# Norm statistics summed on the PE, gate-weight loads moved to the Pool queue behind a data fence, conv-state output from SBUF, full-height selector tiles

A Trainium2 kernel in Tile, reviewed for correctness before it was run.

## The reference

~~~python
import math
import jax, jax.numpy as jnp
from jax import lax
import numpy as np
D_MODEL = 2048
BATCH = 1
SEQ = 256
DEPTH = 2
DEC_BATCH = 8
DEC_SEQ = 1
PAST_LEN = 2048
PAGE_SIZE = 128
D_MIX = D_MODEL
M_HEADS = 4
M_DV = D_MIX // (2 * M_HEADS)
M_DK = M_DV // 2
G_HEADS = 8
G_DK = D_MIX // (2 * G_HEADS)
G_DV = G_DK
CONV_W = 4
G_CONV_CH = G_HEADS * (2 * G_DK + G_DV)
X_HEADS = 4
X_DH = 128
N_MEM = 256
D_FF = -(-8 * D_MODEL // (3 * 256)) * 256
CHUNK = 64
GATE_CAP = 15.0
EPS = 1e-6
SPLIT_SIZES = (M_HEADS * M_DK, M_HEADS * M_DK, M_HEADS * M_DV, M_HEADS * M_DV, M_HEADS, M_HEADS,
               G_HEADS * G_DK, G_HEADS * G_DK, G_HEADS * G_DV, G_HEADS * G_DV, G_HEADS, G_HEADS)
N_IN = sum(SPLIT_SIZES)
SPLIT_IDX = tuple(int(s) for s in np.cumsum(SPLIT_SIZES)[:-1])
kernel_name = 'hybrid_mlstm_gdn_memory_decoder_step'
def rmsnorm(x, g):
    xf = x.astype(jnp.float32)
    y = xf * lax.rsqrt(jnp.mean(xf * xf, axis=-1, keepdims=True) + EPS)
    return (y * g.astype(jnp.float32)).astype(x.dtype)
def l2norm(x):
    return x * lax.rsqrt(jnp.sum(x * x, axis=-1, keepdims=True) + EPS)
def softcap(x, cap):
    return cap * jnp.tanh(x / cap)
def to_chunks(a, L):
    B, T = a.shape[0], a.shape[1]
    return jnp.moveaxis(a.reshape((B, T // L, L) + a.shape[2:]), 1, 0)
def from_chunks(a):
    a = jnp.moveaxis(a, 0, 1)
    return a.reshape((a.shape[0], a.shape[1] * a.shape[2]) + a.shape[3:])
def causal_conv(x, buf, w):
    T = x.shape[1]
    xp = jnp.concatenate([buf.astype(x.dtype), x], axis=1)
    y = xp[:, 0:T] * w[0]
    for j in range(1, CONV_W):
        y = y + xp[:, j:j + T] * w[j]
    return jax.nn.silu(y), xp[:, -(CONV_W - 1):]
def mlstm_chunkwise(q, k, v, i_pre, logf, C0, n0, m0):
    L = math.gcd(q.shape[1], CHUNK)
    causal = jnp.tril(jnp.ones((L, L), dtype=bool))
    def step(carry, xs):
        C, n, m = carry
        qc, kc, vc, ic, fc = xs
        b = jnp.cumsum(fc, axis=1)
        D = b[:, :, None, :] - b[:, None, :, :] + ic[:, None, :, :]
        D = jnp.where(causal[None, :, :, None], D, -jnp.inf)
        inter = b + m[:, None, :]
        m_t = jnp.maximum(inter, jnp.max(D, axis=2))
        Wts = jnp.exp(D - m_t[:, :, None, :]) * jnp.einsum('bthd,bshd->btsh', qc, kc)
        a = jnp.exp(inter - m_t)
        num = a[..., None] * jnp.einsum('bthd,bhde->bthe', qc, C) + jnp.einsum('btsh,bshe->bthe', Wts, vc)
        nq = a * jnp.einsum('bthd,bhd->bth', qc, n) + jnp.sum(Wts, axis=2)
        h = num / jnp.maximum(jnp.abs(nq), jnp.exp(-m_t))[..., None]
        m_new = m_t[:, -1]
        decay = jnp.exp(b[:, -1] + m - m_new)
        w_s = jnp.exp(b[:, -1:, :] - b + ic - m_new[:, None, :])
        C_new = decay[..., None, None] * C + jnp.einsum('bsh,bshd,bshe->bhde', w_s, kc, vc)
        n_new = decay[..., None] * n + jnp.einsum('bsh,bshd->bhd', w_s, kc)
        return (C_new, n_new, m_new), h
    xs = (to_chunks(q, L), to_chunks(k, L), to_chunks(v, L), to_chunks(i_pre, L), to_chunks(logf, L))
    (C, n, m), h = lax.scan(step, (C0, n0, m0), xs)
    return from_chunks(h), C, n, m
def gdn_chunked(q, k, v, log_a, beta, S0):
    L = math.gcd(q.shape[1], CHUNK)
    incl = jnp.tril(jnp.ones((L, L), dtype=bool))
    strict = jnp.tril(jnp.ones((L, L), dtype=bool), -1)
    def step(S, xs):
        qc, kc, vc, gc, bc = xs
        g = jnp.cumsum(gc, axis=1)
        G = g[:, :, None, :] - g[:, None, :, :]
        decay_ts = jnp.exp(jnp.where(incl[None, :, :, None], G, -jnp.inf))
        kk = jnp.einsum('bthd,bshd->btsh', kc, kc)
        A = jnp.where(strict[None, :, :, None], decay_ts * kk * bc[:, None, :, :], 0.0)
        eg = jnp.exp(g)
        rhs = vc - eg[..., None] * jnp.einsum('bthd,bhde->bthe', kc, S)
        U = lax.linalg.triangular_solve(jnp.transpose(A, (0, 3, 1, 2)), jnp.transpose(rhs, (0, 2, 1, 3)),
                                        left_side=True, lower=True, unit_diagonal=True)
        wu = bc[..., None] * jnp.transpose(U, (0, 2, 1, 3))
        qk = jnp.einsum('bthd,bshd->btsh', qc, kc) * decay_ts
        o = eg[..., None] * jnp.einsum('bthd,bhde->bthe', qc, S) + jnp.einsum('btsh,bshe->bthe', qk, wu)
        wend = jnp.exp(g[:, -1:, :] - g)
        S_new = jnp.exp(g[:, -1])[..., None, None] * S + jnp.einsum('bsh,bshd,bshe->bhde', wend, kc, wu)
        return S_new, o
    xs = (to_chunks(q, L), to_chunks(k, L), to_chunks(v, L), to_chunks(log_a, L), to_chunks(beta, L))
    S, o = lax.scan(step, S0, xs)
    return from_chunks(o), S
def parallel_mixer(h, w_in, b_i, b_f, m_norm, conv_w, A_log, dt_bias, g_norm, w_out, C0, n0, m0, S0, conv0):
    f32 = jnp.float32
    B, T, _ = h.shape
    proj = h @ w_in
    mq, mk, mv, mo, mi, mf, gq, gk, gv, gz, ga, gb = jnp.split(proj, SPLIT_IDX, axis=-1)
    q = mq.reshape(B, T, M_HEADS, M_DK).astype(f32)
    k = mk.reshape(B, T, M_HEADS, M_DK).astype(f32) * (M_DK ** -0.5)
    v = mv.reshape(B, T, M_HEADS, M_DV).astype(f32)
    i_pre = softcap(mi.astype(f32) + b_i.astype(f32), GATE_CAP)
    logf = jax.nn.log_sigmoid(softcap(mf.astype(f32) + b_f.astype(f32), GATE_CAP))
    hm, C, n, m = mlstm_chunkwise(q, k, v, i_pre, logf, C0.astype(f32), n0.astype(f32), m0.astype(f32))
    hm = rmsnorm(hm, m_norm) * jax.nn.sigmoid(mo.reshape(B, T, M_HEADS, M_DV).astype(f32))
    qkv, conv_new = causal_conv(jnp.concatenate([gq, gk, gv], axis=-1), conv0, conv_w)
    cq, ck, cv = jnp.split(qkv, [G_HEADS * G_DK, 2 * G_HEADS * G_DK], axis=-1)
    q2 = l2norm(cq.reshape(B, T, G_HEADS, G_DK).astype(f32)) * (G_DK ** -0.5)
    k2 = l2norm(ck.reshape(B, T, G_HEADS, G_DK).astype(f32))
    v2 = cv.reshape(B, T, G_HEADS, G_DV).astype(f32)
    log_a = -jnp.exp(A_log.astype(f32)) * jax.nn.softplus(ga.astype(f32) + dt_bias.astype(f32))
    beta = jax.nn.sigmoid(gb.astype(f32))
    o, S = gdn_chunked(q2, k2, v2, log_a, beta, S0.astype(f32))
    o = rmsnorm(o, g_norm) * jax.nn.silu(gz.reshape(B, T, G_HEADS, G_DV).astype(f32))
    mixed = jnp.concatenate([hm.reshape(B, T, -1), o.reshape(B, T, -1)], axis=-1).astype(h.dtype)
    return mixed @ w_out, (C, n, m, S, conv_new)
def mem_kv(mem, g_mem, wk, wv):
    B = mem.shape[0]
    mh = rmsnorm(mem, g_mem)
    return ((mh @ wk).reshape(B, N_MEM, X_HEADS, X_DH), (mh @ wv).reshape(B, N_MEM, X_HEADS, X_DH))
def cross_attn(h, mk, mv, wq, wo):
    B, T, _ = h.shape
    q = (h @ wq).reshape(B, T, X_HEADS, X_DH)
    s = jnp.einsum('bthd,bmhd->bhtm', q, mk.astype(q.dtype)).astype(jnp.float32) * (X_DH ** -0.5)
    p = jax.nn.softmax(s, axis=-1).astype(h.dtype)
    o = jnp.einsum('bhtm,bmhd->bthd', p, mv.astype(h.dtype)).reshape(B, T, X_HEADS * X_DH)
    return o @ wo
def swiglu(h, w_gate, w_up, w_down):
    return (jax.nn.silu(h @ w_gate) * (h @ w_up)) @ w_down
def block(x, lp, mk, mv, C0, n0, m0, S0, conv0):
    (g_mix, w_in, b_i, b_f, m_norm, conv_w, A_log, dt_bias, g_norm, w_out,
     g_x, wq, wo, g_ffn, w_gate, w_up, w_down) = lp
    mix, st = parallel_mixer(rmsnorm(x, g_mix), w_in, b_i, b_f, m_norm, conv_w, A_log, dt_bias, g_norm, w_out,
                             C0, n0, m0, S0, conv0)
    x = x + mix
    x = x + cross_attn(rmsnorm(x, g_x), mk, mv, wq, wo)
    x = x + swiglu(rmsnorm(x, g_ffn), w_gate, w_up, w_down)
    return x, st
def setup_inputs(seed: int = 0) -> dict:
    key = jax.random.key(seed)
    ks = iter(jax.random.split(key, 48))
    f32 = jnp.float32
    def nrm(shape, scale):
        return scale * jax.random.normal(next(ks), shape, f32)
    def gain(shape):
        return 1.0 + nrm(shape, 0.02)
    d = {}
    d['x_prompt'] = nrm((BATCH, SEQ, D_MODEL), 1.0)
    d['x_sample'] = nrm((DEC_BATCH, DEC_SEQ, D_MODEL), 1.0)
    d['mem_prompt'] = nrm((BATCH, N_MEM, D_MODEL), 1.0)
    d['state_mlstm_C'] = nrm((DEPTH, DEC_BATCH, M_HEADS, M_DK, M_DV), 0.1)
    d['state_mlstm_n'] = nrm((DEPTH, DEC_BATCH, M_HEADS, M_DK), 0.1)
    d['state_mlstm_m'] = nrm((DEPTH, DEC_BATCH, M_HEADS), 1.0)
    d['state_gdn_S'] = nrm((DEPTH, DEC_BATCH, G_HEADS, G_DK, G_DV), 0.3)
    d['state_gdn_conv'] = nrm((DEPTH, DEC_BATCH, CONV_W - 1, G_CONV_CH), 1.0)
    d['cache_mem_k'] = nrm((DEPTH, DEC_BATCH, N_MEM, X_HEADS, X_DH), 1.0)
    d['cache_mem_v'] = nrm((DEPTH, DEC_BATCH, N_MEM, X_HEADS, X_DH), 1.0)
    d['norm_mix'] = gain((DEPTH, D_MODEL))
    d['w_in'] = nrm((DEPTH, D_MODEL, N_IN), D_MODEL ** -0.5)
    d['mlstm_b_i'] = nrm((DEPTH, M_HEADS), 0.1)
    d['mlstm_b_f'] = jnp.linspace(3.0, 6.0, M_HEADS, dtype=f32)[None, :] + nrm((DEPTH, M_HEADS), 0.1)
    d['mlstm_norm'] = gain((DEPTH, M_HEADS, M_DV))
    d['gdn_conv_w'] = nrm((DEPTH, CONV_W, G_CONV_CH), CONV_W ** -0.5)
    d['gdn_A_log'] = jnp.log(jax.random.uniform(next(ks), (DEPTH, G_HEADS), f32, 1.0, 16.0))
    dt = jnp.exp(jax.random.uniform(next(ks), (DEPTH, G_HEADS), f32, math.log(1e-3), math.log(1e-1)))
    d['gdn_dt_bias'] = dt + jnp.log(-jnp.expm1(-dt))
    d['gdn_norm'] = gain((DEPTH, G_HEADS, G_DV))
    d['w_out'] = nrm((DEPTH, D_MIX, D_MODEL), D_MIX ** -0.5)
    d['norm_xattn'] = gain((DEPTH, D_MODEL))
    d['norm_mem'] = gain((DEPTH, D_MODEL))
    d['xattn_wq'] = nrm((DEPTH, D_MODEL, X_HEADS * X_DH), D_MODEL ** -0.5)
    d['xattn_wk'] = nrm((DEPTH, D_MODEL, X_HEADS * X_DH), D_MODEL ** -0.5)
    d['xattn_wv'] = nrm((DEPTH, D_MODEL, X_HEADS * X_DH), D_MODEL ** -0.5)
    d['xattn_wo'] = nrm((DEPTH, X_HEADS * X_DH, D_MODEL), (X_HEADS * X_DH) ** -0.5)
    d['norm_ffn'] = gain((DEPTH, D_MODEL))
    d['ffn_w_gate'] = nrm((DEPTH, D_MODEL, D_FF), D_MODEL ** -0.5)
    d['ffn_w_up'] = nrm((DEPTH, D_MODEL, D_FF), D_MODEL ** -0.5)
    d['ffn_w_down'] = nrm((DEPTH, D_FF, D_MODEL), D_FF ** -0.5)
    d['norm_final'] = gain((D_MODEL,))
    return d
def reference(x_prompt, x_sample, mem_prompt, state_mlstm_C, state_mlstm_n, state_mlstm_m, state_gdn_S,
              state_gdn_conv, cache_mem_k, cache_mem_v, norm_mix, w_in, mlstm_b_i, mlstm_b_f, mlstm_norm,
              gdn_conv_w, gdn_A_log, gdn_dt_bias, gdn_norm, w_out, norm_xattn, norm_mem, xattn_wq, xattn_wk,
              xattn_wv, xattn_wo, norm_ffn, ffn_w_gate, ffn_w_up, ffn_w_down, norm_final):
    f32 = jnp.float32
    B = x_prompt.shape[0]
    yp, ys = x_prompt, x_sample
    pC, pn, pm, pS, pconv, pk, pv = [], [], [], [], [], [], []
    sC, sn, sm, sS, sconv = [], [], [], [], []
    for l in range(DEPTH):
        lp = (norm_mix[l], w_in[l], mlstm_b_i[l], mlstm_b_f[l], mlstm_norm[l], gdn_conv_w[l], gdn_A_log[l],
              gdn_dt_bias[l], gdn_norm[l], w_out[l], norm_xattn[l], xattn_wq[l], xattn_wo[l], norm_ffn[l],
              ffn_w_gate[l], ffn_w_up[l], ffn_w_down[l])
        mk_p, mv_p = mem_kv(mem_prompt, norm_mem[l], xattn_wk[l], xattn_wv[l])
        yp, (C, n, m, S, cv) = block(
            yp, lp, mk_p, mv_p,
            jnp.zeros((B, M_HEADS, M_DK, M_DV), f32), jnp.zeros((B, M_HEADS, M_DK), f32),
            jnp.zeros((B, M_HEADS), f32), jnp.zeros((B, G_HEADS, G_DK, G_DV), f32),
            jnp.zeros((B, CONV_W - 1, G_CONV_CH), x_prompt.dtype))
        pC.append(C); pn.append(n); pm.append(m); pS.append(S); pconv.append(cv); pk.append(mk_p); pv.append(mv_p)
        ys, (C, n, m, S, cv) = block(
            ys, lp, cache_mem_k[l], cache_mem_v[l], state_mlstm_C[l], state_mlstm_n[l], state_mlstm_m[l],
            state_gdn_S[l], state_gdn_conv[l])
        sC.append(C); sn.append(n); sm.append(m); sS.append(S); sconv.append(cv)
    y_prompt = rmsnorm(yp, norm_final)
    y_sample = rmsnorm(ys, norm_final)
    return (y_prompt, y_sample,
            jnp.stack(pC), jnp.stack(pn), jnp.stack(pm), jnp.stack(pS), jnp.stack(pconv), jnp.stack(pk), jnp.stack(pv),
            jnp.stack(sC), jnp.stack(sn), jnp.stack(sm), jnp.stack(sS), jnp.stack(sconv))
_drawn_inputs = setup_inputs
def setup_inputs(seed=0):
    import zlib
    import numpy as np
    out = dict(_drawn_inputs(seed))
    spreads = {}
    factors = {'mlstm_norm': 4.817,
     'gdn_norm': 4.228,
     'norm_xattn': 8.0,
     'norm_mem': 2.78,
     'norm_ffn': 2.688,
     'norm_final': 2.77}
    for name, (base, spread) in spreads.items():
        noise = np.random.default_rng([zlib.crc32(name.encode()), seed]).standard_normal(out[name].shape)
        drawn = base * np.exp(spread * noise) if base else spread * noise
        out[name] = __import__('jax').numpy.asarray(drawn.astype(out[name].dtype))
    for name, factor in factors.items():
        out[name] = (out[name] * factor).astype(out[name].dtype)
    return out
~~~

## The kernel before

This version passed the check below.

Parts that the change does not touch are left out, as marked.

~~~python
from contextlib import ExitStack
import concourse.bass as bass
import concourse.tile as tile
from concourse import mybir
from concourse.masks import make_identity
from concourse._compat import with_exitstack
F32 = mybir.dt.float32
F32R = mybir.dt.float32r
AF = mybir.ActivationFunctionType
ALU = mybir.AluOpType
AX = mybir.AxisListType
PSUM = bass.MemoryType.PSUM
P = 128
D = 2048
KT = D // P
T = 256
NB = 8
C = T + NB
DFF = 5632
NFF = DFF // P
LAYERS = 2
MH, DK, DV = 4, 128, 256
GH = 8
XH = 4
MEM = 256
EPS = 1e-6
WB, VB, SB, NV = 10, 6, 6, 6
PRIO = 1000
# ... lines 29 to 32 left out
RI, RF, RA, RB = 0, 32, 64, 96
# ... lines 34 to 39 left out
def kernel_body(ctx: ExitStack, tc: tile.TileContext, io: dict, outs: list):
    nc = tc.nc
    (y_p, y_s, p_C, p_n, p_m, p_S, p_conv, p_k, p_v, s_C, s_n, s_m, s_S, s_conv) = outs
    act, dve, pool, pe = nc.scalar, nc.vector, nc.gpsimd, nc.tensor
    def copy(out, in_, scale=1.0):
        act.activation(out, in_, AF.Copy, scale=scale)
# ... lines 46 to 64 left out
    def spawn(gen, after=0.0):
        c = [clock[0] + after, gen]
        chains.append(c)
        return c
    def pump():
# ... lines 70 to 79 left out
    cp = ctx.enter_context(tc.tile_pool(name="const", bufs=1))
    big = ctx.enter_context(tc.tile_pool(name="big", bufs=1))
    ring = ctx.enter_context(tc.tile_pool(name="ring", bufs=4))
    hid = ctx.enter_context(tc.tile_pool(name="hid", bufs=2))
    sm = ctx.enter_context(tc.tile_pool(name="small", bufs=2))
    acc = ctx.enter_context(tc.tile_pool(name="acc", bufs=2, space=PSUM))
    pm = ctx.enter_context(tc.tile_pool(name="misc", bufs=4, space=PSUM))
    def ps(name):
        return pm.tile([P, 512], F32, name=name, tag="m")
    ident = cp.tile([P, P], F32, name="ident")
    make_identity(nc, ident)
    ones = cp.tile([P, P], F32, name="ones")
    dve.memset(ones, 1.0)
    epsb = cp.tile([P, 1], F32, name="epsb")
    dve.memset(epsb, EPS)
    hp, hm = cp.tile([P, 8], F32, name="hp"), cp.tile([P, 8], F32, name="hm")
    dve.memset(hp, 0.5)
    dve.memset(hm, -0.5)
    def power(t, e):
        if len(t.shape) == 3:
            e = e[:t.shape[0], :t.shape[1] * t.shape[2]].rearrange("p (a b) -> p a b", a=t.shape[1])
        else:
            e = e[:t.shape[0], :t.shape[1]]
        tt(t, t, e, ALU.pow, pool)
    shf = cp.tile([P, P], F32, name="shf")
# ... lines 105 to 111 left out
    while b < P:
        nb = P // (2 * b)
        m = cp.tile([P, nb], F32, name=f"up{b}")
# ... lines 115 to 121 left out
    twos = cp.tile([P, GH + MH], F32R, name="twos")
# ... lines 123 to 125 left out
    msk = cp.tile([P, NB], F32, name="msk")
# ... lines 127 to 130 left out
    hsel = cp.tile([32, XH], F32, name="hsel")
    dve.tensor_reduce(out=hsel, in_=ident[:32, :32].rearrange("p (b h) -> p h b", h=XH), axis=AX.X, op=ALU.add)
    gsb = cp.tile([P, 96], F32, name="gsb")
    pool.memset(gsb, 0.0)
    cst = cp.tile([P, 4, P], F32, name="cst")
    pack = hid.tile([P, 4, C], F32, name="pack", tag="hh")
    def pack_load(r, i, src):
        nc.sync.dma_start(out=pack[r:r + src.shape[0], i, :P], in_=src)
    def pack_turn(i, r, n):
        pt = ps("pt_cst")
        tr(pt[:, :n], pack[r:r + n, i, :P], n, r)
        copy(cst[:, i, r:r + n], pt[:, :n])
    def pack_loads():
        for l in range(LAYERS):
            pack_load(0, 2 + l, io["gdn_conv_w"][l].rearrange("j (t p) -> (j t) p", p=P))
        for i, n in enumerate(("norm_xattn", "norm_mem", "norm_ffn")):
            pack_load(32 * i + 32, 0, io[n].rearrange("l (t p) -> (l t) p", p=P))
        pack_load(0, 1, io["norm_final"].rearrange("(t p) -> t p", p=P))
# ... lines 149 to 151 left out
    def consts():
# ... lines 153 to 156 left out
        gate_consts()
    def gain(kind, l, t):
        i = {"mix": 0, "x": 32, "mem": 64, "ffn": 96}.get(kind)
        if kind == "final":
            return cst[:, 1, t:t + 1]
        return cst[:, 0, i + 16 * l + t:i + 16 * l + t + 1]
# ... lines 163 to 169 left out
    def gate_consts():
        for l in range(LAYERS):
            g = cp.tile([P, 2], F32, name=f"gb{l}")
            pool.memset(g, 0.0)
            for r, n, c in ((RI, "mlstm_b_i", 0), (RF, "mlstm_b_f", 0), (RA, "gdn_dt_bias", 0), (RA, "gdn_A_log", 1)):
                k = io[n].shape[1]
                nc.gpsimd.dma_start(out=g[r:r + k, c:c + 1], in_=io[n][l].rearrange("(h o) -> h o", o=1))
            bias.append(g[:, 0:1])
            alog.append(g[:, 1:2])
    xT = big.tile([P, KT, C], F32, name="xT")
    def split(h, l, src):
# ... lines 181 to 185 left out
    def block(src, r0, nk, f0):
        fw = 1024 // nk
        raw = ring.tile([P, nk, fw], F32, name="raw", tag="raw", bufs=4)
        h = ring.tile([P, nk, fw], F32R, name="wh", tag="wh", bufs=3)
        lo = ring.tile([P, nk, fw], F32R, name="wl", tag="wl", bufs=3)
        with tc.high_priority(offset=PRIO):
            nc.sync.dma_start(out=raw, in_=src[r0:r0 + nk * P, f0:f0 + fw].rearrange("(k p) f -> p k f", p=P))
            split(h, lo, raw)
        return h, lo
    def stream(src, r0, nk, f0, xs, n=2):
        out = [acc.tile([P, 512], F32, name=f"acc{j}", tag=f"a{j}")[:, :C] for j in range(2)]
# ... lines 197 to 210 left out
    def add_stream(src, r0, nk, hh, hl, nx=None, n=2):
        for g in range(KT // n):
            o = stream(src, r0, nk, g * n * P, lambda k: (hh[:, k], hl[:, k]), n)
            for j in range(n):
                t = n * g + j
                with tc.high_priority(offset=PRIO):
                    tt(xT[:, t], o[j], xT[:, t], ALU.add)
                    if nx is not None:
                        nx.tile(t)
    class Norm:
        def __init__(self, kind, l):
            self.kind, self.l, self.ahead = kind, l, None
            self.sa = [sm.tile([P, C], F32, name=f"sa{i}", tag=f"sa{i}", bufs=1) for i in range(2)]
            if kind == "final":
                self.y = fin.tile([P, 3, D], F32, name="y", tag="yy", bufs=1)
                self.xg, self.turns, self.pt, self.last = {}, [], {}, []
                return
            self.r = sm.tile([P, C], F32, name="rstd", tag="rstd", bufs=1)
            self.h = big.tile([P, KT, C], F32R, name="xh", tag="xh")
            self.l_ = big.tile([P, KT, C], F32R, name="xl", tag="xl")
        def __call__(self, k):
            if self.ahead is not None:
                self.ahead(k)
            return self.h[:, k], self.l_[:, k]
        def tile(self, t, src=None):
            g = gain(self.kind, self.l, t)
            if self.kind == "final":
                self.xg[t] = fin.tile([P, C], F32, name="xg", tag="xg", bufs=8)
                copy(self.xg[t], xT[:, t], scale=g)
                if t % 4 == 3:
                    self.turns.append(spawn(self.turn(t - 3), 2500.0))
            else:
                copy(self.h[:, t], xT[:, t] if src is None else src, scale=g)
                stt(self.l_[:, t], xT[:, t], g, self.h[:, t].bitcast(F32), ALU.mult, ALU.subtract)
            if self.kind == "final" and t >= KT - 2:
                self.last.append(sm.tile([P, C], F32, name="sq", tag="sq"))
                tt(self.last[-1], xT[:, t], xT[:, t], ALU.mult)
            elif t < 2:
                act.activation(self.sa[t], xT[:, t], AF.Square)
            else:
                q = sm.tile([P, C], F32, name="sq", tag="sq")
                act.activation(q, xT[:, t], AF.Square)
                tt(self.sa[t % 2], self.sa[t % 2], q, ALU.add, pool)
        def turn(self, t0):
            for c in range(3):
                w = P if c < 2 else NB
                pt = ps("yT")
                for i in range(4):
                    tr(pt[:w, i * P:(i + 1) * P], self.xg[t0 + i][:, c * P:c * P + w])
                if t0 == KT - 4:
                    self.pt[c] = pt
                else:
                    copy(self.y[:w, c, t0 * P:t0 * P + 512], pt[:w])
                yield 0.0
        def rstd(self):
            first = self.ahead is not None
            while self.ahead is not None:
                yield 500.0
            tt(self.sa[0], self.sa[0], self.sa[1], ALU.add, pool)
            yield 3900.0 if first else 8000.0
            pq = ps("ssq")
            mm(pq[:, :C], ones, self.sa[0])
            act.activation(self.r, pq[:, :C], AF.Ln, bias=epsb, scale=1.0 / D)
            act.activation(self.r, self.r, AF.Exp, scale=-0.5)
    def hidden(name):
        return (hid.tile([P, 4, C], F32R, name=name + "h", tag="hh"), hid.tile([P, 4, C], F32R, name=name + "l", tag="hl"))
    def scaled(o, nx, out, k=1.0):
        with tc.high_priority(offset=PRIO):
            for j in range(len(o)):
                if k == 1.0:
                    tt(out[:, j], o[j], nx.r, ALU.mult)
                else:
                    stt(out[:, j], o[j], k, nx.r, ALU.mult, ALU.mult)
    def load_block_of_gates(l, M):
        g = M.w("graw", (KT, 24))
        w = io["w_in"][l].rearrange("(k p) f -> p k f", p=P)
        nc.scalar.dma_start(out=g[:, :, 0:8], in_=w[:, :, IF0:IF0 + 8])
        nc.scalar.dma_start(out=g[:, :, 8:24], in_=w[:, :, AB0:AB0 + 16])
        return g
    def gate_stream(nx, graw):
        o = ps("accg")[:, :C]
        for half in range(2):
            h = ring.tile([P, 8, P], F32R, name="gh", tag="wh", bufs=3)
            lo = ring.tile([P, 8, P], F32R, name="gl", tag="wl", bufs=3)
            (dve if half else pool).memset(h.bitcast(F32), 0.0)
            (dve if half else pool).memset(lo.bitcast(F32), 0.0)
            for r, c, n in ((RI, 0, 4), (RF, 4, 4), (RA, 8, 8), (RB, 16, 8)):
                split(h[:, :, r:r + n], lo[:, :, r:r + n], graw[:, 8 * half:8 * half + 8, c:c + n])
            for k in range(8):
# ... lines 300 to 302 left out
                mm(o, h[:, k], xl, False, False)
                mm(o, lo[:, k], xh, False, t == KT - 1)
                pump()
        return o
    class Gates:
        pass
    def gates(l, o, nx, mx, G, rstd):
        def gt(name):
            return mx.tile([P, C], F32, name=name, tag=name)
        def gtmp(name):
            return mx.tile([P, C], F32, name=name, tag="w", bufs=WB)
        while any(c is rstd for c in chains):
            yield 500.0
        with tc.high_priority(offset=PRIO):
# ... lines 317 to 336 left out
            for c in range(2):
                init = 0.0 if c == 0 else z[lf, P - 1:P]
                dve.tensor_tensor_scan(out=z[lf, c * P:(c + 1) * P], data0=ones[lf, :], data1=y[lf, c * P:(c + 1) * P],
                                       initial=init, op0=ALU.mult, op1=ALU.add)
            copy(z[0:4], y[0:4])
# ... lines 342 to 347 left out
            for c in range(2):
                dve.tensor_tensor_scan(out=t1[la, c * P:(c + 1) * P], data0=ones[la, :], data1=y[la, c * P:(c + 1) * P],
                                       initial=0.0, op0=ALU.mult, op1=ALU.add)
            lb = slice(96, 128)
# ... lines 352 to 355 left out
        with tc.high_priority(offset=PRIO):
# ... lines 357 to 359 left out
            m0 = mx.tile([P, NB], F32, name="m0", tag="m0")
# ... lines 361 to 371 left out
            tq = mx.tile([P, T], F32R, name="g_tq", tag="g_tq")
# ... lines 373 to 377 left out
            sg = mx.tile([P, 3, NB], F32, name="sg", tag="sgt")
# ... lines 379 to 389 left out
        with tc.high_priority(offset=PRIO):
# ... lines 391 to 393 left out
            gT = mx.tile([P, 2, P], F32, name="gT", tag="gT")
# ... lines 395 to 398 left out
            gn = mx.tile([NB, 28], F32, name="gn", tag="gn")
            for i, at, n in ((0, RA, 8), (8, RB, 8), (16, RF, 4), (20, P + RF, 4), (24, 2 * P + RF, 4)):
                copy(gn[:, i:i + n], pn[:NB, at:at + n])
            pg = ps("pg")
            mm(pg[:, :96], ones, gsb)
            gs = mx.tile([P, 96], F32, name="gs", tag="gs")
            copy(gs, pg[:, :96])
            eg, en = (mx.tile([P, GH], F32, name=x, tag=x) for x in ("eg", "en"))
            act.activation(eg, gT[:, 1, RA:RA + GH], AF.Exp)
            dve.tensor_scalar(out=en, in0=eg, scalar1=-1.0, scalar2=None, op0=ALU.mult)
            em = mx.tile([P, 2, MH], F32, name="em", tag="em")
# ... lines 410 to 420 left out
    def rank1(S, k3, r3, decay, mx, w):
        n = 512 // w
        for b0 in range(0, NB, n):
            wm = mx.tile([P, n, w], F32R, name="wm", tag="wm", bufs=2)
# ... lines 425 to 436 left out
    def state_parts(S, M):
        h, lo = (M.mx.tile([P] + list(S.shape[1:]), F32R, name=x, tag="w", bufs=WB) for x in ("sh", "sl"))
# ... lines 439 to 441 left out
    class Mix:
        def __init__(self, mx):
            self.mx = mx
        def w(self, name, shape=(4, P)):
            return self.mx.tile([P] + list(shape), F32, name=name, tag="w", bufs=WB)
        def v(self, name, shape=(2, P)):
            return self.mx.tile([P] + list(shape), F32, name=name, tag="v", bufs=VB)
        def n(self, name, shape=(2, P)):
            return self.mx.tile([P] + list(shape), F32, name=name, tag="n", bufs=NV)[:NB]
        def s(self, name):
            return self.mx.tile([P, 2, C], F32, name=name, tag="s", bufs=SB)
        def y(self, name):
            return self.mx.tile([P, 2, C], F32, name=name, tag=name, bufs=2 if name == "y0" else 1)
        def e(self, name, shape):
            return self.mx.tile([P] + list(shape), F32, name=name, tag="e", bufs=2)
        def c(self, name, shape=(4,)):
            return self.mx.tile([P] + list(shape), F32, name=name, tag=name, bufs=2)
        def junk(self, p=P):
            return self.mx.tile([P, DV], F32, name="junk", tag="junk", bufs=1)[:p]
# ... lines 461 to 464 left out
    def gdn_decay(g, G, M, R):
        while not G.ready:
            yield 500.0
        h0 = 2 * g
# ... lines 469 to 471 left out
        E = M.e("E", (4, P))
# ... lines 473 to 481 left out
    def gdn_prompt(l, g, s, G, M, R):
# ... lines 483 to 509 left out
        N, W = M.w("N"), M.w("W")
# ... lines 511 to 747 left out
    def mlstm_prompt(l, h, q, k, v, G, M, R, ncol):
# ... lines 749 to 756 left out
        W = M.w("mW", (384,))
# ... lines 758 to 764 left out
        vn = M.mx.tile([P, 2, DV + 1], F32, name="mvn", tag="y", bufs=1)
# ... lines 766 to 777 left out
        Co = M.mx.tile([P, DV + 1], F32, name="Co", tag="y", bufs=1)
        copy(Co, pC_[:, :DV + 1])
        nc.sync.dma_start(out=p_C[l, 0, h], in_=Co[:, :DV])
        pool.tensor_copy(out=ncol[:, h:h + 1], in_=Co[:, DV:DV + 1])
        hn = M.w("hn", (2, DV))
# ... lines 783 to 805 left out
    def mlstm_sample(l, g, q, k, vs, G, M, R, Cs, smp):
        h0 = 2 * g
        kv, k3, r3 = smp[:3]
        if len(smp) == 4:
            smp.append(M.mx.tile([P, 2, 384], F32R, name="kqz", tag="kq"))
# ... lines 811 to 822 left out
        ns = M.n("nN")
        nc.gpsimd.dma_start(out=ns, in_=io["state_mlstm_n"][l, :, h0:h0 + 2])
        yield 5400.0
        pn = ps("sT")
        for j in range(2):
            tr(pn[:, j * P:(j + 1) * P], kv[:, j])
        kn, qn = M.n("skn"), M.n("sqn")
        vN = M.w("svn", (2, DV))[:NB]
        for i, d in enumerate((kn, qn, vN[:, :, :P], vN[:, :, P:])):
            copy(d, pn[32 * i:32 * i + NB, :T].rearrange("p (h t) -> p h t", h=2))
        pqC = ps("sqC")
        for j in range(2):
            for b0 in range(0, NB, 2):
                h, lo = state_parts(Cs[j][:, b0:b0 + 2], M)
                yield 3500.0
                for b in (b0, b0 + 1):
                    for x in (h, lo):
                        mm(pqC[:72, j * DV:(j + 1) * DV], kqz[:, j, b * 40 + 32:b * 40 + 104], x[:, b - b0],
                           b == 0 and x is h, b == NB - 1 and x is lo)
        hN = M.w("shn", (2, DV))[:NB]
        copy(hN, pqC[64:64 + NB].rearrange("p (h t) -> p h t", h=2))
# ... lines 844 to 846 left out
        qk, qd = M.c("sqk", (2,))[:NB], M.c("sqd", (2,))[:NB]
        tt(pr, qn, kn, ALU.mult)
        dve.tensor_reduce(out=qk, in_=pr, axis=AX.X, op=ALU.add)
        tt(pr, qn, ns, ALU.mult)
        dve.tensor_reduce(out=qd, in_=pr, axis=AX.X, op=ALU.add)
        tt(qk, qk, gw, ALU.mult)
# ... lines 853 to 861 left out
        for j in range(2):
            stt(ns[:, j], ns[:, j], ga_[:, j:j + 1], kn[:, j], ALU.mult, ALU.add)
        nc.sync.dma_start(out=s_n[l, :, h0:h0 + 2], in_=ns)
        three(k3, kn, False)
        three(r3, vN, True)
# ... lines 867 to 872 left out
        for j in range(2):
            yield from rank1(Cs[j], k3[:, j], r3[:, j], av[:, j], M.mx, DV)
            nc.sync.dma_start(out=s_C[l, :, h0 + j].rearrange("b k v -> k b v"), in_=Cs[j])
        while R.z[1] is None:
            yield 500.0
# ... lines 878 to 887 left out
    def mlstm_inputs(l, g, nx, G, M, R, ncol, st, smp):
# ... lines 889 to 891 left out
        for j in range(2):
            Ct = st.tile([P, NB, DV], F32, name="Ct", tag="st")
            nc.gpsimd.dma_start(out=Ct, in_=io["state_mlstm_C"][l, :, h0 + j].rearrange("b k v -> k b v"))
            Cs.append(Ct)
        q, k = M.s("q"), M.s("k")
        scaled(stream(w_in, 0, KT, Q0 + 256 * g, nx), nx, q)
        scaled(stream(w_in, 0, KT, K0 + 256 * g, nx), nx, k, DK ** -0.5)
        vs = M.c("mvs", (4, NB))
        for j in range(2):
            spawn(mlstm_decay(h0 + j, G, M, R))
        c = []
        for j in range(2):
            v = M.y("y0")
            scaled(stream(w_in, 0, KT, V0 + 256 * (h0 + j), nx), nx, v)
            pool.tensor_copy(out=vs[:, 2 * j:2 * j + 2], in_=v[:, :, T:C])
            c.append(spawn(mlstm_prompt(l, h0 + j, q, k, v, G, M, R, ncol)))
        c.append(spawn(mlstm_sample(l, g, q, k, vs, G, M, R, Cs, smp)))
        return c
    def mlstm_z(l, g, nx, M, R):
        for j in range(2):
            o = stream(io["w_in"][l], 0, KT, O0 + 256 * (2 * g + j), nx)
            y0, z = M.y("y0"), M.s("sz")
            scaled(o, nx, y0)
            act.activation(z, y0, AF.Tanh, scale=0.5)
            R.z[j] = z
    class Run:
        pass
    def conv_state(l, M, cb, st):
        bT = M.mx.tile([P, 24, NB, 3], F32, name="bT", tag="y", bufs=1)
        nats = []
        for i in range(2):
            nat = st.tile([24, 1536], F32, name="cnat", tag="st")
            nc.scalar.dma_start(out=nat, in_=io["state_gdn_conv"][l].rearrange("b r c -> (b r) c")[:, i * 1536:(i + 1) * 1536])
            nats.append(nat)
        yield 15000.0 if l == 0 else 7000.0
        for i in range(2):
            pt = ps("cT")
            for t in range(12):
                tr(pt[:, t * 24:(t + 1) * 24], nats[i][:, t * P:(t + 1) * P], 24)
            copy(bT[:, 12 * i:12 * i + 12], pt[:, :288].rearrange("p (t b r) -> p t b r", t=12, r=3))
        tmpc = M.v("tmpc", (24, NB))
        for r in range(3):
            d = cb if r == 0 else tmpc
            tt(d, bT[:, :, :, r], bc(cst[:, 2 + l, 24 * r:24 * r + 24], 2, NB), ALU.mult, pool)
            if r:
                tt(cb, cb, tmpc, ALU.add, pool)
    def conv_out(l, M, rawc):
        yield 1700.0
        pt = ps("rT")
        for i, (a, n) in enumerate(((0, 72), (72, 96), (168, 96))):
            tr(pt[:n, i * P:(i + 1) * P], rawc.rearrange("p r t -> p (r t)")[:, a:a + n])
        ro = M.w("ro", (3, P))
        for i, n in enumerate((72, 96, 96)):
            copy(ro[:n, i], pt[:n, i * P:(i + 1) * P])
        nc.scalar.dma_start(out=s_conv[l, :, 0:2, :].rearrange("b r c -> b (r c)"),
                            in_=io["state_gdn_conv"][l, :, 1:3, :].rearrange("b r c -> b (r c)"))
        nc.scalar.dma_start(out=p_conv[l, 0].rearrange("r (t c) -> (r t) c", c=P), in_=ro[:72, 0])
        for b in range(NB):
            nc.scalar.dma_start(out=s_conv[l, b, 2].rearrange("(t c) -> t c", c=P),
                                in_=ro[24 * (b % 4):24 * (b % 4) + 24, 1 + b // 4])
    def mixers(l, nx, mx, st, nx2):
        M, G = Mix(mx), Gates()
        G.ready = False
        w_out = io["w_out"][l]
        cb = mx.tile([P, 24, NB], F32, name="cb", tag="cb")
        rawc = mx.tile([P, 11, 24], F32, name="rawc", tag="rawc")
        ncol = mx.tile([P, MH], F32, name="ncol", tag="ncol")
        smp = [mx.tile([P, 2, P], F32, name="kv", tag="kv"), mx.tile([P, 2, P], F32R, name="k3", tag="k3"),
               mx.tile([P, 2, DV], F32R, name="r3", tag="r3"), mx.tile([P, 2, 384], F32, name="kqf", tag="kq")]
        for t in smp:
            pool.memset(t if t.dtype == F32 else t.bitcast(F32), 0.0)
        rstd = spawn(nx.rstd())
        conv = spawn(conv_state(l, M, cb, st))
        pump()
        graw = load_block_of_gates(l, M)
        def gates_now():
            spawn(gates(l, gate_stream(nx, graw), nx, mx, G, rstd))
        def first():
            if l == 0:
                gates_now()
            finish(rstd, conv)
        if l:
            gates_now()
        R, gd, hs = [], [], {}
        for g in range(4):
            if g % 2 == 0:
                hs[g // 2] = hidden(f"gd{g}")
            r = Run()
            r.z, r.E, r.at = None, None, 2 * (g % 2)
            r.formed, r.before = False, R[g - 1] if g else None
            r.hh, r.hl = hs[g // 2]
            R.append(r)
            S = st.tile([P, 2, NB, P], F32, name="S", tag="st")
            for j in range(2):
                nc.gpsimd.dma_start(out=S[:, j], in_=io["state_gdn_S"][l, :, 2 * g + j].rearrange("b k v -> k b v"))
            spawn(gdn_decay(g, G, M, r))
            if g == 0:
                s = gdn_inputs(l, g, nx, cb, rawc, M, first)
            else:
                s = gdn_inputs(l, g, nx, cb, rawc, M)
            gd.append(spawn(gdn_prompt(l, g, s, G, M, r)))
            gd.append(spawn(gdn_sample(l, g, s, G, M, r, S, smp)))
            if g:
                gdn_z(l, g - 1, nx, M, R[g - 1])
        spawn(conv_out(l, M, rawc))
        ml = []
        for g in range(2):
            r = Run()
            r.z, r.d = [None, None], [None, None]
            R.append(r)
        ml.append(mlstm_inputs(l, 0, nx, G, M, R[4], ncol, st, smp))
        gdn_z(l, 3, nx, M, R[3])
        finish(*gd[:4])
        add_stream(w_out, 1024, 4, *hs[0])
        hs[2] = R[4].hh, R[4].hl = hidden("ml0")
        mlstm_z(l, 0, nx, M, R[4])
        ml.append(mlstm_inputs(l, 1, nx, G, M, R[5], ncol, st, smp))
        finish(*gd[4:])
        add_stream(w_out, 1536, 4, *hs[1])
# ... lines 1011 to 1023 left out
    class Memory:
        def __init__(self, l, ap):
            self.l, self.ap, self.parts, self.piece = l, ap, {}, {}
            self.q = ap.tile([P, 2, 4], F32, name="mq", tag="mq", bufs=1)
            self.r = ap.tile([P, 2], F32, name="mr", tag="mr", bufs=1)
        def load(self, g):
            p = ring.tile([P, 2, 512], F32, name="memn", tag="raw", bufs=4)
            src = io["mem_prompt"][0, :, g * 512:(g + 1) * 512].rearrange("(c p) d -> p c d", p=P)
            with tc.high_priority(offset=PRIO):
                nc.sync.dma_start(out=p, in_=src)
            self.piece[g] = p
            if g < 2:
                self.parts[g] = hidden("mem")
            else:
                self.parts[g] = [self.ap.tile([P, 4, MEM], F32R, name=f"mem{g}{x}", tag=f"mem{g}{x}", bufs=1)
                                 for x in "hl"]
            for c in range(2):
                junk = self.ap.tile([P, 512], F32, name="junk", tag="kn")
                act.activation(junk, p[:, c], AF.Square, accum_out=self.q[:, c, g:g + 1])
        def tile(self, t):
            h, lo = self.parts[t // 4]
            i = t % 4
            pt = ps("mt")
# ... lines 1047 to 1049 left out
        def first(self):
            self.load(0)
            yield 2300.0
            for t in range(4):
                self.tile(t)
# ... lines 1055 to 1060 left out
        def times(self, src, make):
            o = [acc.tile([P, 512], F32, name=f"kv{j}", tag=f"a{j}") for j in range(2)]
            for t in range(0, KT, 2):
                if make and t % 4 == 0 and t + 4 < KT:
                    self.load(t // 4 + 1)
                if make and t == KT - 4:
                    self.rstd()
                mh, ml = self.parts[t // 4]
                h, lo = block(src, t * P, 2, 0)
                for k in range(2):
                    if make and t + 4 < KT:
                        self.tile(t + 4 + k)
                    for j in range(2):
                        js = slice(j * P, (j + 1) * P)
                        a, z, i = t + k == 0, t + k == KT - 1, t % 4 + k
                        mm(o[j], mh[:, i, js], h[:, k], a, False)
                        mm(o[j], mh[:, i, js], lo[:, k], False, False)
# ... lines 1078 to 1080 left out
    def cross_sample_scores(g, ap, qT, kc, sel, qn, scr):
        gs_ = slice(g * T, (g + 1) * T)
        yield 1600.0
        pt = ps("qn")
        for j in range(2):
            tr(pt[:NB, j * P:(j + 1) * P], qT[:, 2 * g + j, T:C])
        split(qn[0:NB, gs_], qn[32:32 + NB, gs_], pt[:NB, :T])
        yield 1700.0
        for b in range(NB):
            pb = ps("qb")[:, :T]
            mm(pb, sel[:, b], qn[:, gs_])
            kt = kc[g, b]
            if b % 2:
                qb = ap.tile([P, T], F32, name="qbs", tag="qbs")
# ... lines 1095 to 1101 left out
    def cross_sample(l, ap, scr, parts, oh, ol):
        sc = 128 ** -0.5
        pz = ap.tile([P, 2, 544], F32R, name="pz", tag="pz", bufs=1)
        pool.memset(pz.bitcast(F32), 0.0)
        while any(c is x for c in chains for x in parts):
            yield 500.0
        yield 3100.0
# ... lines 1109 to 1111 left out
        mx = ap.tile([32, 1], F32, name="smx", tag="smx", bufs=1)
        su = ap.tile([32, 1], F32, name="ssu", tag="ssu", bufs=1)
        p = ap.tile([32, MEM], F32, name="sp", tag="sp", bufs=1)
# ... lines 1115 to 1126 left out
        for b in range(NB):
            raw = ring.tile([P, 2, 512], F32, name="vc", tag="raw", bufs=4)
            h, lo = ([ap.tile([P, 512], F32R, name=x, tag="kv", bufs=8) for m in range(2)] for x in ("vh", "vl"))
            with tc.high_priority(offset=PRIO):
                nc.sync.dma_start(out=raw, in_=io["cache_mem_v"][l, b].rearrange("(c p) h d -> p c (h d)", p=P))
                for m in range(2):
                    copy(h[m], raw[:, m])
                    tt(lo[m], raw[:, m], h[m].bitcast(F32), ALU.subtract)
            yield 1400.0
            for m in range(2):
                for x in (h, lo):
                    mm(po[:64], pz[:, m, b * 64:(b + 1) * 64], x[m], b == 0 and m == 0 and x is h,
                       b == NB - 1 and m == 1 and x is lo)
        sx = ap.tile([32, XH, P], F32, name="sx", tag="sx", bufs=1)
        so = ap.tile([32, P], F32, name="sos", tag="sos", bufs=1)
# ... lines 1142 to 1149 left out
    def cross_scores(h, ap, qT, kTm, pts, keys):
# ... lines 1151 to 1157 left out
        mx = ap.tile([P, 2], F32, name="mx", tag="mx")
        su = ap.tile([P, 2], F32, name="su", tag="su")
        p = ap.tile([P, 2, MEM], F32, name="p", tag="p")
# ... lines 1161 to 1173 left out
        pT = ap.tile([P, 2, T], F32, name="pT", tag="pT", bufs=XH)
        copy(pT, pt.rearrange("p (m t) -> p m t", m=2))
        pts[h] = pT
    def cross_keys(l, ap, o, mr, kTm):
        kns = []
        for j in range(2):
            kn = ap.tile([P, 512], F32, name="knat", tag="kn")
            copy(kn, o[j], scale=mr[:, j:j + 1])
            nc.sync.dma_start(out=p_k[l, 0, j * P:(j + 1) * P].rearrange("p h d -> p (h d)"), in_=kn)
            kns.append(kn)
        for j in range(2):
            yield 1100.0
# ... lines 1186 to 1189 left out
    def cross(l, nx, ap, n2):
        kc = {}
        for g in range(2):
            for b in range(NB):
                t = ap.tile([P, 2, T], F32, name="kc", tag="kv", bufs=8)
                nc.gpsimd.dma_start(out=t, in_=io["cache_mem_k"][l, b, :, 2 * g:2 * g + 2].rearrange(
                    "(c p) h d -> p c (h d)", p=P))
                kc[g, b] = t
        spawn(nx.rstd())
        kTm = ap.tile([P, XH, MEM], F32, name="kTm", tag="kTm", bufs=1)
        vm = ap.tile([P, 2, 512], F32, name="vm", tag="vm", bufs=1)
        qT = ap.tile([P, XH, C], F32, name="qT", tag="qT", bufs=1)
        mem = Memory(l, ap)
        sel = ap.tile([64, NB, P], F32R, name="sel", tag="sel", bufs=1)
        pool.memset(sel.bitcast(F32), 0.0)
        for i in (0, 32):
            pool.affine_select(out=sel, in_=sel.bitcast(F32), pattern=[[-1, NB], [0, P]], compare_op=ALU.not_equal,
                               fill=1.0, base=-i, channel_multiplier=1)
        qn = ap.tile([64, 512], F32R, name="qn", tag="qn", bufs=1)
        pool.memset(qn.bitcast(F32), 0.0)
        scr = ap.tile([P, 2, NB, XH], F32, name="scr", tag="scr", bufs=1)
        oh, ol = (ap.tile([P, 4, C], F32R, name="at" + x, tag="at" + x, bufs=1) for x in "hl")
        o = stream(io["xattn_wq"][l], 0, KT, 0, nx)
        scaled(o, nx, qT[:, 0:2])
        first = spawn(mem.first())
        parts = [spawn(cross_sample_scores(0, ap, qT, kc, sel, qn, scr))]
        o = stream(io["xattn_wq"][l], 0, KT, 256, nx)
        scaled(o, nx, qT[:, 2:4])
        parts.append(spawn(cross_sample_scores(1, ap, qT, kc, sel, qn, scr)))
        sam = spawn(cross_sample(l, ap, scr, parts, oh, ol))
        finish(first)
        o = mem.times(io["xattn_wk"][l], True)
# ... lines 1222 to 1225 left out
        for j in range(2):
            if j:
                dve.tensor_scalar(out=vm[:, j], in0=o[j], scalar1=mem.r[:, j:j + 1], scalar2=None, op0=ALU.mult)
            else:
                copy(vm[:, j], o[j], scale=mem.r[:, j:j + 1])
            nc.sync.dma_start(out=p_v[l, 0, j * P:(j + 1) * P].rearrange("p h d -> p (h d)"), in_=vm[:, j])
        finish(*pr)
        for h in range(XH):
# ... lines 1234 to 1241 left out
    def ffn(l, nx, fp, n2):
        spawn(nx.rstd())
        last = None
        for f in range(NFF // 4):
            hh, hl = hidden("ff")
            o = stream(io["ffn_w_gate"][l], 0, KT, f * 512, nx, 4)
            sg = fp.tile([P, 4, C], F32, name="fg", tag="fg")
            scaled(o, nx, sg)
            for j in range(0, 4, 2):
                act.activation(sg[:, j:j + 2], sg[:, j:j + 2], AF.Silu)
            for j in range(4):
                tt(sg[:, j], sg[:, j], nx.r, ALU.mult, pool)
            o = stream(io["ffn_w_up"][l], 0, KT, f * 512, nx, 4)
            for j in range(4):
                tt(sg[:, j], o[j], sg[:, j], ALU.mult)
                split(hh[:, j], hl[:, j], sg[:, j])
            if last is not None:
                add_stream(io["ffn_w_down"][l], (f - 1) * 512, 4, *last, n=4)
            last = (hh, hl)
# ... lines 1261 to 1264 left out
    xs_in = [hid.tile([P, 4, C], F32, name=f"xs{i}", tag="hl") for i in range(2)]
    xs_in = [x.rearrange("p a b -> p (a b)")[:NB, :D // 2] for x in xs_in]
    def x_tiles(t0):
        xin = ring.tile([P, 2, 512], F32, name="xin", tag="raw", bufs=4)
        with tc.high_priority(offset=PRIO):
            nc.sync.dma_start(out=xin, in_=io["x_prompt"][0, :, t0 * P:t0 * P + 512].rearrange("(c p) d -> p c d", p=P))
            if t0 == 0:
                for i in range(2):
                    nc.sync.dma_start(out=xs_in[i], in_=io["x_sample"][:, 0, i * (D // 2):(i + 1) * (D // 2)])
        for t in range(t0, t0 + 4):
            pt = ps("xt")
# ... lines 1276 to 1278 left out
            tr(pt[:, T:C], xs_in[t // 8][:, u * P:(u + 1) * P], NB)
            dve.tensor_copy(out=xT[:, t], in_=pt[:, :C])
            nx.tile(t, pt[:, :C])
    def x_ahead(k):
        if k % 4 == 1 and k + 3 < KT:
            x_tiles(k + 3)
        if k == KT - 1:
            nx.ahead = None
    with tc.manual_schedule(engines={mybir.EngineType.PE}):
# ... lines 1288 to 1292 left out
        for l in range(LAYERS):
            with tc.tile_pool(name="mix", bufs=1) as mx, tc.tile_pool(name="state", bufs=2) as st:
                nx = mixers(l, nx, mx, st, lambda: Norm("x", l))
            with tc.tile_pool(name="attn", bufs=2) as ap:
                nx = cross(l, nx, ap, lambda: Norm("ffn", l))
            if l + 1 < LAYERS:
                with tc.tile_pool(name="ffn", bufs=2) as fp:
                    nx = ffn(l, nx, fp, lambda: Norm("mix", l + 1))
            else:
                fin = ctx.enter_context(tc.tile_pool(name="fin", bufs=2))
                nx = ffn(l, nx, fin, lambda: Norm("final", 0))
        tt(nx.sa[0], nx.sa[0], nx.sa[1], ALU.add)
        tt(nx.last[0], nx.last[0], nx.last[1], ALU.add)
        tt(nx.sa[0], nx.sa[0], nx.last[0], ALU.add)
        finish(*nx.turns)
        pr = ps("fr")
        rn = fin.tile([P, 3], F32, name="rn", tag="rn", bufs=1)
        dve.memset(rn, 1.0)
        for c in range(3):
            w = P if c < 2 else NB
            mm(pr[:w, c:c + 1], nx.sa[0][:, c * P:c * P + w], ones[:, 0:1])
        for c in range(3):
            w = P if c < 2 else NB
# ... lines 1316 to 1318 left out
        for q in range(4):
            qs = slice(q * 512, (q + 1) * 512)
            for c in range(3):
# ... lines 1322 to 1328 left out
                if c < 2:
                    (nc.sync, nc.scalar)[c].dma_start(out=y_p[0, c * P:c * P + w, qs], in_=o)
        nc.sync.dma_start(out=y_s[:, 0, :], in_=nx.y[:NB, 2, :])
_INS = ['x_prompt', 'x_sample', 'mem_prompt', 'state_mlstm_C', 'state_mlstm_n', 'state_mlstm_m', 'state_gdn_S',
        'state_gdn_conv', 'cache_mem_k', 'cache_mem_v', 'norm_mix', 'w_in', 'mlstm_b_i', 'mlstm_b_f', 'mlstm_norm',
        'gdn_conv_w', 'gdn_A_log', 'gdn_dt_bias', 'gdn_norm', 'w_out', 'norm_xattn', 'norm_mem', 'xattn_wq', 'xattn_wk',
        'xattn_wv', 'xattn_wo', 'norm_ffn', 'ffn_w_gate', 'ffn_w_up', 'ffn_w_down', 'norm_final']
_OUTS = [(1, 256, 2048), (8, 1, 2048), (2, 1, 4, 128, 256), (2, 1, 4, 128), (2, 1, 4), (2, 1, 8, 128, 128),
         (2, 1, 3, 3072), (2, 1, 256, 4, 128), (2, 1, 256, 4, 128), (2, 8, 4, 128, 256), (2, 8, 4, 128), (2, 8, 4),
         (2, 8, 8, 128, 128), (2, 8, 3, 3072)]
def kernel(**inputs):
# ... lines 1340 to 1346 left out
    for name in _INS:
        a = _np.ascontiguousarray(inputs[name])
        arrays[f"in_{name}_dram"] = a
        io[name] = nc.dram_tensor(f"in_{name}_dram", a.shape, _mybir.dt.from_np(a.dtype), kind="ExternalInput").ap()
    outs = [nc.dram_tensor(f"out_{i}_dram", shape, _mybir.dt.float32, kind="ExternalOutput").ap()
            for i, shape in enumerate(_OUTS)]
    with _tile.TileContext(nc, schedule_with_timeline_sim=True) as tc:
        kernel_body(tc, io, outs)
    r = _run(nc, [arrays], core_ids=[0])
    return tuple(r.results[0][f"out_{i}_dram"] for i in range(len(_OUTS)))
~~~

## The change

The change shortens waits at the phase boundaries. The cross-attention norm leaves its last two squared tiles unsummed and lets an accumulating ones-matmul add them. The gate weights load through the Pool queue, held back in layer 0 by a tiny copy from an x tile so that they do not compete with the first loads, and both layers now form gates after the first projection. The shifted conv state goes out from the SBUF copy already loaded, and `sel` and `qn` grow to 128 partitions so that their matmuls use the full contraction height.

~~~diff
--- before.py
+++ after.py
@@ -225,8 +225,9 @@
                 self.y = fin.tile([P, 3, D], F32, name="y", tag="yy", bufs=1)
                 self.xg, self.turns, self.pt, self.last = {}, [], {}, []
                 return
             self.r = sm.tile([P, C], F32, name="rstd", tag="rstd", bufs=1)
+            self.rest = []
             self.h = big.tile([P, KT, C], F32R, name="xh", tag="xh")
             self.l_ = big.tile([P, KT, C], F32R, name="xl", tag="xl")
         def __call__(self, k):
             if self.ahead is not None:
@@ -249,8 +250,11 @@
                 act.activation(self.sa[t], xT[:, t], AF.Square)
             else:
                 q = sm.tile([P, C], F32, name="sq", tag="sq")
                 act.activation(q, xT[:, t], AF.Square)
+                if self.kind == "x" and t >= KT - 2:
+                    self.rest.append(q)
+                    return
                 tt(self.sa[t % 2], self.sa[t % 2], q, ALU.add, pool)
         def turn(self, t0):
             for c in range(3):
                 w = P if c < 2 else NB
@@ -265,12 +269,15 @@
         def rstd(self):
             first = self.ahead is not None
             while self.ahead is not None:
                 yield 500.0
-            tt(self.sa[0], self.sa[0], self.sa[1], ALU.add, pool)
+            if not self.rest:
+                tt(self.sa[0], self.sa[0], self.sa[1], ALU.add, pool)
             yield 3900.0 if first else 8000.0
             pq = ps("ssq")
-            mm(pq[:, :C], ones, self.sa[0])
+            parts = self.sa + self.rest if self.rest else self.sa[:1]
+            for i, a in enumerate(parts):
+                mm(pq[:, :C], ones, a, i == 0, i == len(parts) - 1)
             act.activation(self.r, pq[:, :C], AF.Ln, bias=epsb, scale=1.0 / D)
             act.activation(self.r, self.r, AF.Exp, scale=-0.5)
     def hidden(name):
         return (hid.tile([P, 4, C], F32R, name=name + "h", tag="hh"), hid.tile([P, 4, C], F32R, name=name + "l", tag="hl"))
@@ -283,10 +290,12 @@
                     stt(out[:, j], o[j], k, nx.r, ALU.mult, ALU.mult)
     def load_block_of_gates(l, M):
         g = M.w("graw", (KT, 24))
         w = io["w_in"][l].rearrange("(k p) f -> p k f", p=P)
-        nc.scalar.dma_start(out=g[:, :, 0:8], in_=w[:, :, IF0:IF0 + 8])
-        nc.scalar.dma_start(out=g[:, :, 8:24], in_=w[:, :, AB0:AB0 + 16])
+        if l == 0:
+            pool.tensor_copy(out=g[:, :, 0:24:23], in_=xT[:, 7, 0:2].unsqueeze(1).to_broadcast([P, KT, 2]))
+        nc.gpsimd.dma_start(out=g[:, :, 0:8], in_=w[:, :, IF0:IF0 + 8])
+        nc.gpsimd.dma_start(out=g[:, :, 8:24], in_=w[:, :, AB0:AB0 + 16])
         return g
     def gate_stream(nx, graw):
         o = ps("accg")[:, :C]
         for half in range(2):
@@ -922,8 +931,10 @@
         for i in range(2):
             nat = st.tile([24, 1536], F32, name="cnat", tag="st")
             nc.scalar.dma_start(out=nat, in_=io["state_gdn_conv"][l].rearrange("b r c -> (b r) c")[:, i * 1536:(i + 1) * 1536])
             nats.append(nat)
+            for r in (1, 2):
+                nc.sync.dma_start(out=s_conv[l, :, r - 1, i * 1536:(i + 1) * 1536], in_=nat[r:3 * NB:3])
         yield 15000.0 if l == 0 else 7000.0
         for i in range(2):
             pt = ps("cT")
             for t in range(12):
@@ -942,10 +953,8 @@
             tr(pt[:n, i * P:(i + 1) * P], rawc.rearrange("p r t -> p (r t)")[:, a:a + n])
         ro = M.w("ro", (3, P))
         for i, n in enumerate((72, 96, 96)):
             copy(ro[:n, i], pt[:n, i * P:(i + 1) * P])
-        nc.scalar.dma_start(out=s_conv[l, :, 0:2, :].rearrange("b r c -> b (r c)"),
-                            in_=io["state_gdn_conv"][l, :, 1:3, :].rearrange("b r c -> b (r c)"))
         nc.scalar.dma_start(out=p_conv[l, 0].rearrange("r (t c) -> (r t) c", c=P), in_=ro[:72, 0])
         for b in range(NB):
             nc.scalar.dma_start(out=s_conv[l, b, 2].rearrange("(t c) -> t c", c=P),
                                 in_=ro[24 * (b % 4):24 * (b % 4) + 24, 1 + b // 4])
@@ -966,13 +975,10 @@
         graw = load_block_of_gates(l, M)
         def gates_now():
             spawn(gates(l, gate_stream(nx, graw), nx, mx, G, rstd))
         def first():
-            if l == 0:
-                gates_now()
+            gates_now()
             finish(rstd, conv)
-        if l:
-            gates_now()
         R, gd, hs = [], [], {}
         for g in range(4):
             if g % 2 == 0:
                 hs[g // 2] = hidden(f"gd{g}")
@@ -1199,14 +1205,14 @@
         kTm = ap.tile([P, XH, MEM], F32, name="kTm", tag="kTm", bufs=1)
         vm = ap.tile([P, 2, 512], F32, name="vm", tag="vm", bufs=1)
         qT = ap.tile([P, XH, C], F32, name="qT", tag="qT", bufs=1)
         mem = Memory(l, ap)
-        sel = ap.tile([64, NB, P], F32R, name="sel", tag="sel", bufs=1)
+        sel = ap.tile([P, NB, P], F32R, name="sel", tag="sel", bufs=1)
         pool.memset(sel.bitcast(F32), 0.0)
         for i in (0, 32):
             pool.affine_select(out=sel, in_=sel.bitcast(F32), pattern=[[-1, NB], [0, P]], compare_op=ALU.not_equal,
                                fill=1.0, base=-i, channel_multiplier=1)
-        qn = ap.tile([64, 512], F32R, name="qn", tag="qn", bufs=1)
+        qn = ap.tile([P, 512], F32R, name="qn", tag="qn", bufs=1)
         pool.memset(qn.bitcast(F32), 0.0)
         scr = ap.tile([P, 2, NB, XH], F32, name="scr", tag="scr", bufs=1)
         oh, ol = (ap.tile([P, 4, C], F32R, name="at" + x, tag="at" + x, bufs=1) for x in "hl")
         o = stream(io["xattn_wq"][l], 0, KT, 0, nx)
~~~

## The check

The check is the build for the chip, then a run in the instruction-level simulator with its race detector on. The run must end, and the outputs must be finite and agree with the reference within bounds. The ways it can end:

A. it passes
B. a data race: two accesses to the same memory (SBUF, PSUM or DRAM) that nothing orders, a PSUM bank conflict among them
C. a semaphore race: a wait that different increments can meet, or an increment or clear that is not ordered with a wait and can change what the wait sees
D. deadlock or hang: instructions wait on each other for ever, whether the build finds the cycle, the simulator stops, or the run times out
E. NaN or inf turns up in an output or on the way
F. wrong values: finite, but they differ from the reference by more than the check allows
G. a read of memory that was never written or still holds another tile's data, or an access out of bounds
H. the build refuses the kernel: no space, an operand or instruction that the hardware rules do not allow, or a check of the builder such as low-precision accumulation
I. the chip stops the program with an error

## The review, before the run

**Fence copy in layer 0 (least trusted).** `load_block_of_gates` now runs `pool.tensor_copy(out=g[:, :, 0:24:23], in_=xT[:, 7, 0:2]...)`. It works as a fence only if the write of `xT[:, 7]` is traced earlier, because Tile orders a read after writes it has already seen.

The writer is `dve.tensor_copy(out=xT[:, t], in_=pt[:, :C])` in `x_tiles`. Group 4..7 comes from `x_ahead`: `if k % 4 == 1 and k + 3 < KT: x_tiles(k + 3)`. With k=1 that is `x_tiles(4)`, with k=5 `x_tiles(8)`, with k=9 `x_tiles(12)`. Only `x_tiles(0)` must come from the hidden start-up lines. Running `x_tiles(4)` there as well would add the squares of tiles 4..7 twice into `sa`, and the earlier version passed.

`x_ahead` fires from `Norm.__call__`, inside the first `stream` of `gdn_inputs`. In `mixers`, `graw = load_block_of_gates(l, M)` stands before the `for g in range(4)` loop, so before that stream. The preceding `pump()` runs `rstd`, which only yields while `ahead` is set, and `conv_state`; neither calls `x_tiles`.

At the copy, tiles 0..3 of `xT` have a writer and tile 7 has none. The copy gets no RAW edge. The later DVE write gets a WAR edge on the copy, so the copy necessarily runs first. `xT` is allocated by then, but those two columns were never written, and the simulator holds NaN there.

The NaN lands in columns 0 and 23 of `g`. The two DMAs cover 0:8 and 8:24 and are ordered after the copy, so the values would be replaced. The outputs would therefore be clean if nothing objects to the read itself. A simulator that checks operands stops at this Pool instruction.

**`rest` in Norm.** For kind "x", t=14 and t=15 keep `q`, which takes both `sq` slots (`small` has bufs=2). The next `sq` tiles belong to Norm "ffn", traced after the x `rstd` matmuls. The slots therefore free without a cycle.

The sums are complete: `sa[0]` and `sa[1]` hold tiles 0..13 and `rest` holds 14 and 15. Four matmuls go to one bank, start at i==0 and stop at i==3, with no yield between them. The early `return` skips only the final add. Kind "final" never calls `rstd`, so its missing `rest` is harmless.

**Conv state output.** Row b*3+r of `nat` is state row r. `nat[r:3 * NB:3]` gives 8 rows for r=1 and for r=2, written to `s_conv` rows 0 and 1, as the reference requires. The partition step is in dim 0 of a DMA, not of a compute instruction. The `st` slot waits for these reads. The destinations are disjoint from `s_conv[l, b, 2]`.

**Gate order in layer 1.** Tracing now matches layer 0: `graw` takes its `w` slot first, gates wait for `rstd`, and `finish(rstd, conv)` follows. `accg` holds one of four `m` banks. No new slot cycle is visible.

**Pool-queue loads.** Each gate DMA has 128*16 = 2048 short runs, which is modest. The data and layout are unchanged.

**`sel` and `qn`.** Both are fully memset. For p >= 64, neither p-b nor p-32-b is zero, so the added `sel` rows stay zero. The added `qn` rows are zero too, so K=128 adds nothing.

**Numerics.** Only the order of an fp32 sum changes.

The main doubt is whether the unwritten read is refused as such, reported as a NaN on the way, or hidden by the overwrite.

A 0.23, B 0.02, C 0.01, D 0.04, E 0.18, F 0.02, G 0.46, H 0.03, I 0.01

Forecast: G.

## The result

The version read memory that it had not written, or went out of bounds.

~~~text
RuntimeError: Attempt to read data for sbuf tensor xT_152 (id: 25) accessed memory that's uninitialized
~~~

## The repair

A later version passed the same check. Against the failing version:

~~~diff
--- before.py
+++ after.py
@@ -966,21 +966,27 @@
         rawc = mx.tile([P, 11, 24], F32, name="rawc", tag="rawc")
         ncol = mx.tile([P, MH], F32, name="ncol", tag="ncol")
         smp = [mx.tile([P, 2, P], F32, name="kv", tag="kv"), mx.tile([P, 2, P], F32R, name="k3", tag="k3"),
                mx.tile([P, 2, DV], F32R, name="r3", tag="r3"), mx.tile([P, 2, 384], F32, name="kqf", tag="kq")]
         for t in smp:
             pool.memset(t if t.dtype == F32 else t.bitcast(F32), 0.0)
         rstd = spawn(nx.rstd())
         conv = spawn(conv_state(l, M, cb, st))
         pump()
-        graw = load_block_of_gates(l, M)
+        graw = []
+        def load_gates():
+            graw.append(load_block_of_gates(l, M))
+        if l == 0:
+            nx.later = load_gates
+        else:
+            load_gates()
         def gates_now():
-            spawn(gates(l, gate_stream(nx, graw), nx, mx, G, rstd))
+            spawn(gates(l, gate_stream(nx, graw[0]), nx, mx, G, rstd))
         def first():
             gates_now()
             finish(rstd, conv)
         R, gd, hs = [], [], {}
         for g in range(4):
             if g % 2 == 0:
                 hs[g // 2] = hidden(f"gd{g}")
             r = Run()
             r.z, r.E, r.at = None, None, 2 * (g % 2)
@@ -1282,18 +1288,20 @@
             for c in range(2):
                 tr(pt[:, c * P:(c + 1) * P], xin[:, c, (t - t0) * P:(t - t0 + 1) * P])
             u = t % 8
             tr(pt[:, T:C], xs_in[t // 8][:, u * P:(u + 1) * P], NB)
             dve.tensor_copy(out=xT[:, t], in_=pt[:, :C])
             nx.tile(t, pt[:, :C])
     def x_ahead(k):
         if k % 4 == 1 and k + 3 < KT:
             x_tiles(k + 3)
+        if k == 9:
+            nx.later()
         if k == KT - 1:
             nx.ahead = None
     with tc.manual_schedule(engines={mybir.EngineType.PE}):
         pack_turn(0, 0, 32)
         x_tiles(0)
         pack_loads()
         spawn(consts(), 5000.0)
         nx.ahead = x_ahead
         for l in range(LAYERS):
~~~

## Which parts matter

Each of these was run through the same check:

- only the part of the repair at lines 975 to 977 (from `graw = load_block_of_gates(l, M)`) of the failing version: was refused by the build ("IndexError: list index out of range /   line 1001, in mixers: s = gdn_inputs(l, g, nx, cb, rawc, M, first) /   line 722, in gdn_inputs: then()")

## Why

The fault is the fence line that the change adds to `load_block_of_gates` for layer 0: `pool.tensor_copy(out=g[:, :, 0:24:23], in_=xT[:, 7, 0:2].unsqueeze(1).to_broadcast([P, KT, 2]))`. It is meant to hold the gate loads back until tile 7 of `xT` exists. It stands in code order before any instruction that writes tile 7, so it cannot wait for one.

The context lines of the repair show the start-up: `pack_turn(0, 0, 32)`, `x_tiles(0)`, `pack_loads()`, the spawn of `consts`, then `nx.ahead = x_ahead`. `x_tiles(0)` loops `for t in range(t0, t0 + 4)`, so at that point tiles 0 to 3 have a writer, `dve.tensor_copy(out=xT[:, t], in_=pt[:, :C])`.

`mixers` then runs for layer 0. It spawns `rstd` and `conv_state`, pumps, and calls `graw = load_block_of_gates(l, M)`. Only after that does the loop `for g in range(4)` reach `gdn_inputs`, whose stream asks the norm for its tiles and so calls `x_ahead`.

The condition `k % 4 == 1 and k + 3 < KT` gives `x_tiles(4)` at k = 1, `x_tiles(8)` at k = 5 and `x_tiles(12)` at k = 9. Tile 7 is first written by the call at k = 1.

Dependencies are recorded as instructions are traced. The copy finds no earlier write of `xT[:, 7]`. The DVE write that comes later is made to follow the copy, the reverse of what a fence needs. The Pool copy therefore reads two columns that nothing has filled, and the simulator reports `Attempt to read data for sbuf tensor xT_152 (id: 25) accessed memory that's uninitialized`. The message names the tensor but not the instruction. This copy is the only new read of `xT` in the change.

The repair has two halves that need each other. In `mixers`, the load becomes `load_gates`, which layer 0 stores in `nx.later` instead of calling, and the result is kept in the list `graw`. In `x_ahead`, the lines `if k == 9:` and `nx.later()` call it. They stand after the `x_tiles` call of the same trip, so at k = 9 tiles 0 to 15 all have writers. The copy now has a true read-after-write edge on tile 7, and the two DMAs into `g` follow the copy. This cures the fault, because the fence now orders what it was written to order.

The run of the first half alone confirms that it needs the second. Nothing calls `nx.later`, the list stays empty, and the build stops with `IndexError: list index out of range` when `first` reaches `graw[0]` through `then()`. The `x_ahead` lines alone were not run; no visible line would have set `nx.later`.

The `else: load_gates()` branch keeps layer 1 as it was. Layer 1 never had the fence, which is under `if l == 0`.

The rest of the change stays unchanged in the version that passed: the `rest` squares, the `s_conv` stores from `nat`, the 128-partition `sel` and `qn`, the move to the Pool queue and the single place for `gates_now`. None of them caused the failure.

The evidence does not settle why k = 9 was picked over another trip. By the code, any trip from k = 1 on, after its `x_tiles` call and before the gates are formed, would order the read (not run). It also does not show how much time the fence saves.

## On a chip

By the code, the results would probably survive on a chip: the copy fills only columns 0 and 23 of `g`, and the DMAs into `0:8` and `8:24` overwrite both and are ordered after it. The harm would be that the fence holds nothing back, so the gate loads start early and the timing purpose is lost. This rests on the code alone; nothing was run on a chip.

## The review in hindsight

The review found the cause and chose the right letter. The deciding step was counting the calls of `x_tiles` against the position of `load_block_of_gates`: "With k=1 that is `x_tiles(4)`", set beside the fact that the load "stands before the `for g in range(4)` loop, so before that stream".

It closed the main gap, the start-up lines it could not see, by a sound argument. A second `x_tiles(4)` there would have added the squares of tiles 4 to 7 twice into `sa`, yet the earlier version passed. The context lines of the repair now show `x_tiles(0)` alone.

It also separated the read from its effect: columns 0 and 23 of `g` are overwritten, so clean outputs do not excuse the read. That left doubt between G, E and a pass, and the run settled it for G. Its clearances of `rest`, the conv store, `sel` and `qn` and the gate order agree with the repaired version, which keeps them all and passes.

## What to carry to other kernels

When a dummy read is added as a fence, find the instruction that writes the bytes it reads and check that it is traced earlier; a write traced later is ordered after the read, so the fence is inverted. Producers run from a callback inside a later loop need their trips counted out to see when each tile gets its writer. A `tensor_copy` that reads unwritten SBUF fails this check even where the value is overwritten before use. When a load is deferred into a callback, the call and the store of the callback must both be in place; the run of half the repair shows what happens without the call.
